# Hybrid block of gated recurrence, Fourier mixing and mixture of experts

A Trainium2 kernel in Tile, and a series of changes to it. Each change is traced through the code, then its result is given.

The kernel normalises and modulates two sequences, projects them with split F32R matmuls, runs a recurrence in both directions beside a Fourier branch, and then routes 256 tokens to 32 experts. For each expert `page4` brings gate, up and down weights into rotating pages, `prep` gathers token columns by one-hot matmuls, `gate_up` and `down` run their matmuls on the tensor engine, and the vector engine adds the result into `x_pg`. Each expert's `down` runs one step late through `pend`, and `further_blocks` handles tokens beyond the capacity of 64. All tiles come from pools with fixed slot counts per tag, and semaphores derived from each tile's recorded accesses order the engines. A closing root-mean-square norm scales `x_pg` and two queues store it.

## The inputs

The reference program's inputs, by name, type and shape:

~~~text
x: float32 [1, 256, 1024]
c: float32 [1, 1024]
ctx: float32 [1, 256, 1024]
c_ctx: float32 [1024]
w_mod: float32 [1, 1024, 6144]
b_mod: float32 [1, 6144]
norm1_g: float32 [1, 1024]
norm2_g: float32 [1, 1024]
w_in: float32 [1, 1024, 5664]
conv_w: float32 [1, 3, 3, 2048]
a_log: float32 [1, 2, 8]
dt_bias: float32 [1, 2, 8]
gdn_norm_g: float32 [1, 128]
w_fourier_out: float32 [1, 512, 1024]
w_gdn_out: float32 [1, 1024, 1024]
w_merge_out: float32 [1, 1024, 1024]
w_router: float32 [1, 1024, 32]
b_router: float32 [1, 32]
w_gate: float32 [1, 32, 1024, 1024]
b_gate: float32 [1, 32, 1024]
w_up: float32 [1, 32, 1024, 1024]
b_up: float32 [1, 32, 1024]
w_down: float32 [1, 32, 1024, 1024]
b_down: float32 [1, 32, 1024]
final_norm_g: float32 [1024]
~~~

## The kernel

This version passes the check below. Parts that the changes do not touch are left out, as marked.

~~~python
from contextlib import ExitStack
from itertools import chain
import numpy as np
import concourse.bass as bass
import concourse.tile as tile
from concourse import mybir
from concourse._compat import with_exitstack
F32 = mybir.dt.float32
F32R = mybir.dt.float32r
U32 = mybir.dt.uint32
I32 = mybir.dt.int32
AF = mybir.ActivationFunctionType
ALU = mybir.AluOpType
AX = mybir.AxisListType
PSUM = bass.MemoryType.PSUM
D = 1024
EPS = 1e-6
DK = 128
NE = 32
CAP = 64
NOV = 15
NPP = 5
NSG = 3
NPP2 = 3
FT = ((1, 1, 0, 0, 1, 0, 0, 0, 0, 0, 0, 1, 1, 0, 0, 0), 3)
MODB = (0, 2, 0, 1, 1, 3, 1, 0, 2, 2, 2, 2)
EP = 1
FP = 1
AG = ((2, 2), (2, 1))
ZV = (0, 0, 1, 0, 0, 0, 0, 0)
NKR = 2
BP = (1, 2)
EN1 = 'GG'
EN2 = 'VV'
NZ = 1
FS = (1, 1, 1, 1, 1, 1, 2, 3, 1, 3, 3, 3, 3, 2, 0, 2)
KOFF, QOFF, VOFF, BOFF, ZOFF, FOFF, GAOFF, GBOFF = 512, 0, 1024, 2048, 2080, 3104, 3616, 4640
_C = {}
# ... lines 39 to 44 left out
NCST = _o
NKEPT, NEARLY = _C["mle"][0], _C["cl"][0]
def _constants():
    a = np.zeros((128, NCST), np.float32)
    def put(n, v):
        o, w = _C[n]
        a[:, o:o + w] = v
# ... lines 52 to 84 left out
def hybrid_block(es: ExitStack, tc: tile.TileContext, cst, x, c, ctx, c_ctx, w_mod, b_mod, norm1_g, norm2_g, w_in,
# ... lines 86 to 88 left out
    V, A, G, PE, SP = nc.vector, nc.scalar, nc.gpsimd, nc.tensor, nc.sync
    mm = PE.matmul
    cp = es.enter_context(tc.tile_pool(name="cp", bufs=1))
    pk = es.enter_context(tc.tile_pool(name="pk", bufs=2))
    pp = es.enter_context(tc.tile_pool(name="pp", bufs=NPP, side="right"))
    t1 = es.enter_context(ExitStack())
    tmp = t1.enter_context(tc.tile_pool(name="tmp", bufs=2))
    ring = es.enter_context(ExitStack())
    sg = ring.enter_context(tc.tile_pool(name="sg", bufs=NSG, side="right"))
    rg = ring.enter_context(tc.tile_pool(name="rg", bufs=3, side="right"))
    ps = t1.enter_context(tc.tile_pool(name="ps", bufs=1, space=PSUM))
    _nb = {"pj": 2, "pf": 2, "sc": 4}
    _tb = {"a": 3, "b": 2, "bv": 2, "rr": 2, "ye": 2, "ff": 3, "mr": 1}
    def P(tag):
        return ps.tile([128, 512], F32, name="ps_" + tag, tag=tag, bufs=_nb[tag])
    def T(tag):
        return tmp.tile([128, 512], F32, name=tag, tag=tag, bufs=_tb[tag])
    def sm(name, *shape):
        return cp.tile([128, *shape], F32, name=name)
    def smt(name, *shape):
        return tmp.tile([128, *shape], F32, name=name, bufs=1)
    def page(name, dtype=F32, tag="sg"):
        return (sg if tag == "sg" else pk).tile([128, 2048], dtype, name=name, tag=tag)
    def pages(name, dtype=F32):
        t_ = pp.tile([128, 4096], dtype, name=name, tag="pp")
        return [t_[:, 0:2048], t_[:, 2048:4096]]
    def load(src, name, tag="sg", t_=None):
        t_ = page(name, tag=tag) if t_ is None else t_
        n = src.shape[1]
        SP.dma_start(out=t_.rearrange("p (a b) -> p a b", a=n), in_=src)
        return t_.rearrange("p (a b) -> p a b", a=n)
    def kview(w):
        return w.rearrange("(k p) n -> p k n", p=128)
    def bc3(ap, a, b):
        return ap.rearrange("p (o n) -> p o n", o=1).broadcast_to([128, a, b])
    last_raw = [None]
    def raw_tile(src):
        r = rg.tile([128, 1024], F32, name="raw", tag="raw", bufs=3)
        last_raw[0] = SP.dma_start(out=r.rearrange("p (k n) -> p k n", k=src.shape[1]), in_=src).ins
        return r
    def wsplit(src, eng, r=None):
        k = src.shape[1]
        r = r or raw_tile(src)
        hi = rg.tile([128, 1024], F32R, name="hi", tag="hi", bufs=3)
        lo = rg.tile([128, 1024], F32R, name="lo", tag="lo", bufs=3)
        A.copy(hi, r)
        eng.tensor_tensor(out=lo, in0=r, in1=hi.bitcast(F32), op=ALU.subtract)
        return [v.rearrange("p (k n) -> p k n", k=k) for v in (hi, lo)]
    def mm3(out_, pairs, start=True, stop=True):
        n = len(pairs)
        for i, ((sh_, sl_), (mh_, ml_)) in enumerate(pairs):
            mm(out_, sh_, mh_, start=start and i == 0, stop=False)
            mm(out_, sh_, ml_, start=False, stop=False)
            mm(out_, sl_, mh_, start=False, stop=stop and i == n - 1)
    xcp = pages("xcp")
    x0_pg = load(x[0].rearrange("(t p) d -> p t d", p=128), "x0_pg", t_=xcp[0])
    ctx_pg = load(ctx[0].rearrange("(t p) d -> p t d", p=128), "ctx_pg", t_=xcp[1])
    cs, cs1 = sm("cs", NKEPT), smt("cs1", NEARLY - NKEPT)
    rows = T("b")
# ... lines 148 to 156 left out
    def C(n):
        o, w = _C[n]
        return cs[:, o:o + w] if o < NKEPT else cs1[:, o - NKEPT:o - NKEPT + w]
    ident = C("ident")
    par32 = (C("ev"), C("od"))
# ... lines 162 to 167 left out
    brb = smt("brb", 32)
    G.dma_start(out=brb, in_=b_router.broadcast_to([128, 32]))
    def wcols(off, n, ks=8, k0=0):
        return kview(w_in[0])[:, k0:k0 + ks, off:off + n]
    wm, kraw = [], []
    for hc in range(2):
        wm.append([w.rearrange("p (k w n) -> p k w n", k=2, w=2) for _ in range(2) for w in pages("wm")])
        for k in range(8):
            SP.dma_start(out=wm[hc][k // 2][:, k % 2],
                         in_=w_mod[0, k * 128:(k + 1) * 128, 0:2048].rearrange("p (w n) -> p w n", w=2)[:, :, 512 * hc:512 * hc + 512])
        if hc == 0:
            SP.dma_start(out=wba, in_=kview(w_in[0])[:, :, BOFF:BOFF + 32])
            kraw = [raw_tile(wcols(KOFF + 128 * h, 128)) for h in range(NKR)]
    SP.dma_start(out=cs1, in_=cst[:, NKEPT:NEARLY])
    SP.dma_start(out=wr, in_=kview(w_router[0]))
    colv, cvw = smt("colv", 40), smt("cvw", 144)
    p = P("sc")
# ... lines 185 to 190 left out
    def cw(tap, j):
        o = tap * 16 + j
        return cvw[:, o:o + 1]
    scT = smt("scT", 8, 32)
    V.memset(scT, 0.0)
    A.activation(scT[:, :, 0:2], colv[:, 0:16].rearrange("p (s k) -> p k s", s=2), AF.Silu)
    sh1, a1 = smt("sh1", 8, 2), smt("a1", 8, 2)
    def mod_a(hc):
        pm = P("sc")
        for k in range(8):
            for j in range(4):
                mm(pm[32 * j:32 * j + 32, 0:256], scT[:, k, :], wm[hc][k // 2][:, k % 2, j // 2, 256 * (j % 2):256 * (j % 2) + 256],
                   start=(k == 0), stop=(k == 7))
        mrow = T("a")
# ... lines 205 to 208 left out
        ptv = pt[:, 0:256].rearrange("p (q w jj m) -> p w jj q m", q=2, w=2, jj=2)
        ks = slice(4 * hc, 4 * hc + 4)
        for w, dst in ((0, sh1), (1, a1)):
            V.tensor_tensor(out=dst[:, ks].rearrange("p (jj q) s -> p jj q s", jj=2), in0=ptv[:, w, :, :, 0:2],
# ... lines 213 to 220 left out
    seqs = (ctx_pg, x0_pg)
    junk = page("junk").rearrange("p (t d) -> p t d", t=2)
    for s in range(2):
        for t in range(2):
            A.activation(junk[:, t, :], seqs[s][:, t, :], AF.Square, accum_out=ss[:, 2 * s + t:2 * s + t + 1])
    V.tensor_scalar(ss, ss, 1.0 / D, EPS, op0=ALU.mult, op1=ALU.add)
    G.tensor_tensor(out=rstd, in0=ss, in1=mh[:, 0:4], op=ALU.pow)
    for s in range(2):
        for t in range(2):
            V.tensor_scalar_mul(seqs[s][:, t, :], seqs[s][:, t, :], rstd[:, 2 * s + t:2 * s + t + 1])
    us = [[v.rearrange("p (k t) -> p k t", k=8) for v in pages(f"u{s}", F32R)] for s in range(2)]
    def u(s, k, c0=0, c1=256):
        return [us[s][q][:, k, c0:c1] for q in range(2)]
    mrow2 = []
    dram = es.enter_context(tc.tile_pool(name="dram", bufs=1, space=bass.MemoryType.DRAM))
    mdram = dram.tile([2, 4, 512], F32, name="mdram")
    def fill_mod():
        for b in range(2):
            o = 2048 + 2048 * b
            mr = T("mr") if b == 0 else sm("mr1", 512)
            V.memset(mr, 0.0)
            G.dma_start(out=mr[0:128:32, :], in_=b_mod[0, o:o + 2048].rearrange("(j n) -> j n", j=4))
# ... lines 243 to 254 left out
            if b == 1:
                V.tensor_tensor(out=mr, in0=mr, in1=nr, op=ALU.mult)
            mrow2.append(mr)
            SP.dma_start(out=mdram[b], in_=mr[0:128:32, :])
    def take(gen, n=1):
        for _ in range(n):
            next(gen, 0)
# ... lines 262 to 315 left out
    for d in range(2):
        r = lg[:, :, 8 * d:8 * d + 8]
        mm(p[:, 32 * d:32 * d + 32], C("mle" if d == 0 else "mge"), r, start=True, stop=True)
        mm(p[:, 64 + 32 * d:96 + 32 * d], C("mgt" if d == 0 else "mlt"), r, start=True, stop=True)
        mm(p[:, 128 + 64 * d:192 + 64 * d], C("par0" if d == 0 else "par1").broadcast_to([128, 128]), lg, start=True, stop=True)
    ex = smt("ex", 256)
    A.activation(ex, p[:, 0:256], AF.Exp)
# ... lines 323 to 325 left out
    def decay(t, d, lhs, col, dst, eng):
        r = T("rr")
        eng.tensor_tensor(out=r.rearrange("p (h n) -> p h n", h=8),
                          in0=lg[:, t, 8 * d:8 * d + 8].rearrange("p (h o) -> p h o", o=1).broadcast_to([128, 8, 64]),
                          in1=bc3(C(col), 8, 64), op=ALU.mult)
        e = P("sc")
        mm(e, C(lhs), r, start=True, stop=True)
        A.activation(dst, e, AF.Exp)
    ah = [v.rearrange("p (m n) -> p m n", n=64) for v in pages("ah")]
    def conv(raw, has_ctx, j, dst):
        w_ = 512 if has_ctx else 256
        o = 256 if has_ctx else 0
        acc = T("a")
        A.activation(acc[:, :w_], raw[:, :w_], AF.Copy, scale=cw(4, j))
        def tap(ov, iv, wap):
            V.scalar_tensor_tensor(out=ov, in0=iv, scalar=wap, in1=ov, op0=ALU.mult, op1=ALU.add)
        if has_ctx:
            tap(acc[:, 1:256], raw[:, 0:255], cw(3, j))
            tap(acc[:, 0:255], raw[:, 1:256], cw(5, j))
        av = acc[:, o:o + 256].rearrange("p (r c) -> p r c", c=64)
        rv = raw[:, o:o + 256].rearrange("p (r c) -> p r c", c=64)
        for dr in (-1, 0, 1):
            for dc in (-1, 0, 1):
                if dr == 0 and dc == 0:
                    continue
                r0, r1 = max(0, -dr), min(4, 4 - dr)
                c0, c1 = max(0, -dc), min(64, 64 - dc)
                tap(av[:, r0:r1, c0:c1], rv[:, r0 + dr:r1 + dr, c0 + dc:c1 + dc], cw((dr + 1) * 3 + dc + 1, j))
        A.activation(dst, acc[:, :w_], AF.Silu)
    def proj(out_, w, s):
        mm3(out_, [((w[0][:, k, :], w[1][:, k, :]), u(s, k)) for k in range(8)])
    E1 = [dict(V=V, G=G)[e] for e in EN1]
    E2 = [dict(V=V, G=G)[e] for e in EN2]
    rE = [v.rearrange("p (t h n) -> p t h n", t=4, h=8) for v in pages("rE")]
    def decay_a():
        for d in range(2):
            r = rE[d]
            for t in range(4):
                E1[d].tensor_tensor(out=r[:, t], in0=lg[:, t, 8 * d:8 * d + 8].rearrange("p (h o) -> p h o", o=1).broadcast_to([128, 8, 64]),
                                        in1=bc3(C(("cgt", "clt")[d]), 8, 64), op=ALU.mult)
            for t in range(4):
                e = P("sc")
                mm(e, C(("mle", "mge")[d]), r[:, t].rearrange("p h n -> p (h n)"), start=True, stop=True)
                A.activation(ah[d][:, 8 * t:8 * t + 8, :].rearrange("p m n -> p (m n)"), e, AF.Exp)
    def beta_a(d):
        for t in range(4):
            av, r = ah[d][:, 8 * t:8 * t + 8, :], rE[d][:, t]
            E2[d].tensor_tensor(out=r, in0=beta[:, t, 8 * d:8 * d + 8].rearrange("p (h o) -> p h o", o=1).broadcast_to([128, 8, 64]),
                                in1=bc3(C(("cgt", "clt")[d]), 8, 64), op=ALU.mult)
            E2[d].tensor_tensor(out=av, in0=av, in1=r, op=ALU.mult)
    if EP < 0:
        decay_a()
    kT = page("kT", tag="pk").rearrange("p (h t) -> p h t", h=4)
    pkk = [P("sc"), P("sc")]
    tt = page("tt").rearrange("p (d i c) -> p d i c", d=2, i=32)
    G.memset(tt.rearrange("p d i c -> p (d i c)"), 0.0)
    G.memset(tt.rearrange("p d i c -> p d (i c)")[:, :, 0:1024:33], 1.0)
    for h in range(4):
        w = wsplit(wcols(KOFF + 128 * h, 128), V, kraw[h] if h < NKR else None)
        p = P("pj")
        for s in range(2):
# ... lines 387 to 414 left out
    def byh(v):
        return v.rearrange("p (t h o) -> p t h o", t=4, o=1).broadcast_to([128, 4, 4, 2])
# ... lines 417 to 423 left out
    def fill_zf():
        for g in range(4):
            p = P("pf")
            for kq in range(2):
                w = wsplit(wcols(ZOFF + 256 * g, 256, 4, 4 * kq), G)
                for t in range(2):
                    mm3(p[:, 256 * t:256 * t + 256],
                        [(u(1, 4 * kq + k, 128 * t, 128 * t + 128), (w[0][:, k, :], w[1][:, k, :])) for k in range(4)], start=(kq == 0 and t == 0), stop=(kq == 1 and t == 1))
            for hh in range(2):
                r = slice(64 * hh, 64 * hh + 64)
                for t in range(2):
                    A.activation(zg[r, t ^ hh, 256 * g:256 * g + 256], p[r, 256 * t:256 * t + 256], AF.Silu)
            yield
        for t in range(2):
            G.tensor_tensor(out=zg[:, t, :].rearrange("p (h n) -> p h n", h=8), in0=zg[:, t, :].rearrange("p (h n) -> p h n", h=8),
                            in1=bc3(gng_b, 8, 128), op=ALU.mult)
        for g2 in range(2):
            p = P("pf")
            for kq in range(2):
                w = wsplit(wcols(FOFF + 256 * g2, 256, 4, 4 * kq), G)
                for t in range(2):
                    mm3(p[:, 256 * t:256 * t + 256],
                        [(u(1, 4 * kq + k, 128 * t, 128 * t + 128), (w[0][:, k, :], w[1][:, k, :])) for k in range(4)], start=(kq == 0 and t == 0), stop=(kq == 1 and t == 1))
            fs = T("ff")
            A.copy(fs, p)
            yield
            for gl in range(2):
                g = 2 * g2 + gl
                p = P("pf")
                for t in range(2):
                    mm(p, fs[:, 256 * t + 128 * gl:256 * t + 128 * gl + 128], dft[:, 512 * t:512 * t + 512], start=(t == 0), stop=(t == 1))
                y1 = T("ff")
                A.copy(y1, p)
                p = P("pf")
                mm(p[:, 0:256], C("cc"), y1[:, 0:256], start=True, stop=False)
                mm(p[:, 0:256], C("sc"), y1[:, 256:512], start=False, stop=True)
                A.copy(zT[:, 0, g, :], p[:, 0:256])
                V.tensor_tensor(out=zT[:, 1, g, :], in0=p[:, 0:256], in1=zT[:, 0, g, :].bitcast(F32), op=ALU.subtract)
                yield
    zg = page("zg").rearrange("p (t n) -> p t n", t=2)
    fz = fill_zf()
    vtok = [v.rearrange("p (t n) -> p t n", t=2) for v in pages("vtok")]
    mix = smt("mix", 4, 8, 8)
    def factors():
        bn, bn2, cf = smt("bn", 2, 4, 8), smt("bn2", 2, 4, 8), smt("cf", 2, 4, 8)
        for d in range(2):
            V.tensor_tensor(out=bn2[:, d].rearrange("p t (h o) -> p t h o", o=2),
                            in0=beta[:, :, 8 * d:8 * d + 8].rearrange("p t (h o) -> p t h o", o=2), in1=byh(nk2), op=ALU.mult)
        nk = smt("nk", 16)
        G.tensor_tensor(out=nk, in0=ssk, in1=mh, op=ALU.pow)
        for d in range(2):
            V.tensor_tensor(out=bn[:, d].rearrange("p t (h o) -> p t h o", o=2),
                            in0=beta[:, :, 8 * d:8 * d + 8].rearrange("p t (h o) -> p t h o", o=2), in1=byh(nk), op=ALU.mult)
        V.scalar_tensor_tensor(out=cf, in0=bn2, scalar=-1.0, in1=egc, op0=ALU.mult, op1=ALU.mult)
        for q, src in enumerate((bn, cf, erest, egc)):
            dv = mix[:, q].rearrange("p (s n) h -> p s n h", s=2)
            sv = [src[:, d].rearrange("p (s t) h -> p s t h", s=2) for d in range(2)]
            G.tensor_copy(dv[0:64, :, 0:4:2, :], sv[0][0:64])
            G.tensor_copy(dv[64:128, :, 1:4:2, :], sv[0][64:128])
            for t in range(2):
                G.tensor_copy(dv[64:128, :, 2 - 2 * t, :], sv[1][64:128, :, t, :])
                G.tensor_copy(dv[0:64, :, 3 - 2 * t, :], sv[1][0:64, :, t, :])
# ... lines 486 to 540 left out
        def gate(b, j, eng):
            w = wsplit(wcols((GAOFF, GBOFF)[b] + 128 * j, 128), eng)
            p = P("pf")
            proj(p[:, 0:256], w, 1)
            A.activation(gab[b][:, j, :], p[:, 0:256], AF.Sigmoid)
# ... lines 546 to 619 left out
    S = o_st = None
    Sp = [v.rearrange("p (d n) -> p d n", d=2) for v in pages("S")]
    fill = chain(fill_q(), fz, fill_gates())
    for s in range(2):
# ... lines 624 to 626 left out
        for n in range(4):
# ... lines 628 to 631 left out
            R = [slice(64 * hf[d], 64 * hf[d] + 64) for d in range(2)]
# ... lines 633 to 635 left out
            for g in range(2):
# ... lines 637 to 682 left out
                if s == 1:
# ... lines 684 to 689 left out
                    if n < 2:
                        A.copy(isb, p)
                    else:
                        V.tensor_tensor(out=isb, in0=p, in1=o_st[:, sl, gs], op=ALU.add)
                    p = P("sc")
                    for kl in range(2):
                        kh = 2 * g + kl
                        for d in range(2):
                            o = (ti[d] - 2) * 128 + 64 * hf[d]
                            mm(p[R[d], 256 * kl:256 * kl + 256], qT[:, kh, o:o + 64], S[:, d, kh * 256:kh * 256 + 256], start=True, stop=True)
                    for hl in range(4):
                        h = 4 * g + hl
                        V.scalar_tensor_tensor(out=o_st[:, sl, h * 128:h * 128 + 128], in0=p[:, hl * 128:hl * 128 + 128],
                                               scalar=mix[:, 3, st, h:h + 1], in1=isb[:, hl * 128:hl * 128 + 128], op0=ALU.mult, op1=ALU.add)
                take(fill, FS[2 * st + g])
            S = Sn
    for _ in fill:
        pass
    ahead, nload, pp2 = [], [0], []
    order = [(w_gate, 0), (w_up, 0)]
    for e in range(NE):
        order += [(w_gate, e + 1), (w_up, e + 1)] if e + 1 < NE else []
        order.append((w_down, e))
    def page4(src):
        r = nload[0] - NPP
        nload[0] += 1
        pool, tag = (pp, "pp") if r < 0 or r % (NPP + NPP2) >= NPP2 else (pp2[0], "pp2")
        t_ = pool.tile([128, 4096], F32, name="we", tag=tag).rearrange("p (k n) -> p k n", k=4)
        SP.dma_start(out=t_, in_=src)
        return t_
    def fetch(n=1):
        for _ in range(n):
            m, i = divmod(nload[0], 2)
            w, e = order[m]
            ahead.append(page4(w[0, e, 512 * i:512 * i + 512, :].rearrange("(p r) n -> p r n", r=4)))
    def wload():
        if len(ahead) < 2:
            fetch(2 - len(ahead))
        r = ahead[:2]
        del ahead[:2]
        return r
    ms = smt("ms", 2, 8)
    ybT = [v.rearrange("p (k c n) -> p k c n", k=8, c=4) for v in pages("ybT", F32R)]
    for sl in (1, 0):
        for h in range(8):
            junk = T("a")
            A.activation(junk[:, 0:128], o_st[:, sl, h * 128:(h + 1) * 128], AF.Square, accum_out=ms[:, sl, h:h + 1])
        msv = ms[:, sl, :].rearrange("p (h o) -> p h o", o=2)
        V.scalar_tensor_tensor(out=msv, in0=msv, scalar=1.0 / DK, in1=epsn[:, sl, :].rearrange("p (h o) -> p h o", o=1).broadcast_to([128, 4, 2]),
# ... lines 739 to 743 left out
        for hq in range(2):
            p = P("sc")
            for hl in range(4):
                h = 4 * hq + hl
                PE.transpose(p[:, hl * 128:(hl + 1) * 128], o_st[:, sl, h * 128:(h + 1) * 128], ident)
            pv = p.rearrange("p (h c n) -> p h c n", h=4, c=2)
            for hh in range(2):
                ck = ((0, 3), (2, 1))[sl][hh]
# ... lines 752 to 766 left out
    def spread(b, j, dst, q):
        q.dma_start(out=dst, in_=mdram[b, j:j + 1, :].broadcast_to([128, 512]))
        return dst
# ... lines 770 to 783 left out
    def logits(g):
        p = P("sc")
        for t in range(2):
            for kl in range(2):
                PE.transpose(p[:, (2 * t + kl) * 128:(2 * t + kl + 1) * 128], h2[:, t, (2 * g + kl) * 128:(2 * g + kl + 1) * 128], ident)
        hT = T("rr")
        A.copy(hT, p)
        for t in range(2):
            for kl in range(2):
                mm(p_l[:, t * 32:t * 32 + 32], hT[:, (2 * t + kl) * 128:(2 * t + kl + 1) * 128], wr[:, 2 * g + kl, :],
                   start=(g == 0 and t == 0 and kl == 0), stop=(g == 3 and t == 1 and kl == 1))
    for g in range(4):
# ... lines 796 to 808 left out
        gsl = slice(256 * g, 256 * g + 256)
        V.tensor_tensor(out=gv, in0=pv, in1=bc3(g1b[g // 2][:, 256 * (g % 2):256 * (g % 2) + 256], 2, 256), op=ALU.mult)
        V.tensor_tensor(out=x_pg[:, :, gsl], in0=x_pg[:, :, gsl], in1=gv, op=ALU.add)
        for t in range(2):
            A.activation(gv[:, t, :], x_pg[:, t, gsl], AF.Square, scale=1.0 / 32.0, accum_out=ss2[:, t, g:g + 1])
        V.tensor_tensor(out=h2[:, :, gsl], in0=x_pg[:, :, gsl], in1=bc3(a2b[g // 2][:, 256 * (g % 2):256 * (g % 2) + 256], 2, 256), op=ALU.mult)
    logits(3)
    ring.close()
    pp2.append(es.enter_context(tc.tile_pool(name="pp2", bufs=NPP2, side="right", reuse_waits="tile")))
    hp = es.enter_context(tc.tile_pool(name="hp", bufs=1, side="right", reuse_waits="tile"))
    h2p = hp.tile([128, 2, 8, 128], F32, name="h2p")
    with tc.issue_after(last_raw[0]):
        fetch(FT[1])
    rs2 = smt("rs2", 2)
    V.tensor_reduce(out=rs2, in_=ss2, axis=AX.X, op=ALU.add)
    V.tensor_scalar_add(rs2, rs2, EPS)
    G.tensor_tensor(out=rs2, in0=rs2, in1=mh[:, 0:2], op=ALU.pow)
    lo, m8, ixf = smt("lo", 2, 32), smt("m8", 2, 8), smt("ixf", 2, 8)
    ix = tmp.tile([128, 2, 8], U32, name="ix", bufs=1)
    et, sw, msk, wt = smt("et", 2, 4), smt("sw", 2), sm("msk", 2, 32), sm("wt", 2, 32)
    iota = C("iota")
    for t in range(2):
        V.scalar_tensor_tensor(out=lo[:, t, :], in0=p_l[:, 32 * t:32 * t + 32], scalar=rs2[:, t:t + 1], in1=brb, op0=ALU.mult, op1=ALU.add)
        V.max(m8[:, t, :], lo[:, t, :])
        V.max_index(ix[:, t, :], m8[:, t, :], lo[:, t, :])
    V.tensor_copy(ixf, ix)
    hot = T("a")[:, 0:256].rearrange("p (t q e) -> p t q e", t=2, q=4)
    V.tensor_tensor(out=hot, in0=iota[:, 0:32].rearrange("p (a b e) -> p a b e", a=1, b=1).broadcast_to([128, 2, 4, 32]),
                    in1=ixf[:, :, 0:4].rearrange("p t (q o) -> p t q o", o=1).broadcast_to([128, 2, 4, 32]), op=ALU.is_equal)
    V.tensor_reduce(out=msk, in_=hot.rearrange("p t q e -> p t e q"), axis=AX.X, op=ALU.add)
    for t in range(2):
        for kq in range(2):
            V.scalar_tensor_tensor(out=h2p[:, t, 4 * kq:4 * kq + 4, :].rearrange("p r c -> p c r"),
                                   in0=h2[:, t, 512 * kq:512 * kq + 512].rearrange("p (c r) -> p c r", r=4), scalar=rs2[:, t:t + 1],
                                   in1=sh2b[kq].rearrange("p (c r) -> p c r", r=4), op0=ALU.mult, op1=ALU.add)
    p = P("sc")
    mm(p[:, 0:32], C("before"), msk[:, 0, :], start=True, stop=True)
    mm(p[:, 32:64], C("before"), msk[:, 1, :], start=True, stop=False)
    mm(p[:, 32:64], C("ones").broadcast_to([128, 128]), msk[:, 0, :], start=False, stop=True)
    posm = sm("posm", 2, 32)
    V.scalar_tensor_tensor(out=posm, in0=p[:, 0:64].rearrange("p (t n) -> p t n", t=2), scalar=1.0, in1=msk, op0=ALU.add, op1=ALU.mult)
# ... lines 850 to 858 left out
    tmp2 = es.enter_context(tc.tile_pool(name="tmp2", bufs=2, reuse_waits="tile"))
    def T(tag, bufs=2, n=512):
        return tmp2.tile([128, n], F32, name=tag, tag=tag, bufs=bufs)
    ps2 = es.enter_context(tc.tile_pool(name="ps2", bufs=1, space=PSUM, reuse_waits="tile"))
    _nb2 = {"gu": 3, "dn": 1, "tp": 2, "st": 2}
    def Q(tag):
        return ps2.tile([128, 512], F32, name="ps_" + tag, tag=tag, bufs=_nb2[tag])
    biasr = tmp2.tile([128, 1024], F32R, name="biasr", bufs=1)
    bdn = T("ov", 1, 1024)
    pick = cp.tile([128, 64], F32R, name="pick")
    half = sm("half", 2)
    def bias_parts():
        braw = T("xg", 2, 1024)
        for b, src in enumerate((b_gate, b_up)):
            for g in range(2):
                for part in range(2):
                    r = slice(64 * g + 32 * part, 64 * g + 32 * part + 32)
                    A.dma_start(out=braw[r, 512 * b:512 * b + 512], in_=src[0, :, 512 * g:512 * g + 512])
# ... lines 877 to 885 left out
    ov_ei = cp.tile([128, NOV], I32, name="ov_ei")
    ov_h, ov_p, ov_w = sm("ov_h", NOV), sm("ov_p", NOV, 2), sm("ov_w", NOV, 2)
    def first_part():
# ... lines 889 to 920 left out
        nov_i = cp.tile([128, 1], I32, name="nov_i")
# ... lines 922 to 942 left out
            V.tensor_tensor(out=sb_, in0=sel, in1=bc3(posm[:, t, :], NOV, 32), op=ALU.mult)
            V.tensor_reduce(out=ov_p[:, :, t], in_=sb_, axis=AX.X, op=ALU.add)
            V.scalar_tensor_tensor(out=ov_p[:, :, t], in0=ov_b, scalar=-float(CAP), in1=ov_p[:, :, t], op0=ALU.mult, op1=ALU.add)
            yield
            V.tensor_tensor(out=sb_, in0=sel, in1=bc3(wt[:, t, :], NOV, 32), op=ALU.mult)
            V.tensor_reduce(out=ov_w[:, :, t], in_=sb_, axis=AX.X, op=ALU.add)
    last_ow, last_xg = [None], [None]
    def prep(pos, wgt, ne):
        n = 64 * ne
        oh = T("oh", 2)
        ohv = oh[:, 0:2 * n].rearrange("p (t e n) -> p t e n", t=2, e=ne)
        V.tensor_tensor(out=ohv, in0=iota.rearrange("p (a b n) -> p a b n", a=1, b=1).broadcast_to([128, 2, ne, 64]),
                        in1=pos.rearrange("p t (e o) -> p t e o", o=1).broadcast_to([128, 2, ne, 64]), op=ALU.is_equal)
        ow = T("ow", 2)
        owv = ow[:, 0:4 * n].rearrange("p (t e b n) -> p t e b n", t=2, e=ne, b=2)
        for b in range(2):
            last_ow[0] = G.tensor_tensor(out=owv[:, :, :, b, :], in0=ohv,
                                         in1=wgt.rearrange("p t (e o) -> p t e o", o=1).broadcast_to([128, 2, ne, 64]), op=ALU.mult).ins
        xg = T("xg", 2, 512 * ne).rearrange("p (k n) -> p k n", k=8)
        for kq in range(2):
            p = Q("tp")
            for kl in range(4):
                k = 4 * kq + kl
                for t in range(2):
                    mm(p[:, kl * n:(kl + 1) * n], h2p[:, t, k, :], oh[:, n * t:n * t + n], start=(t == 0), stop=(t == 1))
            last_xg[0] = A.copy(xg[:, 4 * kq:4 * kq + 4, :], p[:, 0:4 * n].rearrange("p (k n) -> p k n", k=4)).ins
        def weights():
            wT = T("wT", 2, 256 * ne).rearrange("p (e n) -> p e n", e=ne)
            p = Q("tp")
            for e in range(ne):
                for t in range(2):
                    PE.transpose(p[:, (2 * e + t) * 128:(2 * e + t + 1) * 128], ow[:, 2 * n * t + 128 * e:2 * n * t + 128 * e + 128], ident)
            A.copy(wT, p[:, 0:256 * ne].rearrange("p (e n) -> p e n", e=ne))
            return wT
        return xg, weights
    def rowsel(v):
        t_ = tmp2.tile([128, 128], F32R, name="rowsel", bufs=2)
        G.tensor_copy(t_.rearrange("p (g n) -> p g n", g=2), v.broadcast_to([128, 2, 64]))
        return t_
    def gate_up(wgu, xg, oneh):
        pp = []
        for b in range(2):
            p = Q("gu")
            for k in range(8):
                w = wgu[b][k // 4][:, k % 4, :]
                for g in range(2):
                    mm(p[64 * g:64 * g + 64, :], xg[:, k, :], w[:, 512 * g:512 * g + 512], start=(k == 0), stop=False)
            pp.append(p)
        for b in range(2):
            mm(pp[b], oneh, biasr[:, 512 * b:512 * b + 512], start=False, stop=True)
        gt = T("gt", 1)
        V.tensor_scalar_min(gt, pp[0], 7.0)
        sg = T("sg", 1)
        A.activation(sg, gt, AF.Sigmoid, scale=1.702)
        up = T("up", 1)
        V.tensor_scalar(up, pp[1], 7.0, -7.0, op0=ALU.min, op1=ALU.max)
        V.scalar_tensor_tensor(out=up, in0=up, scalar=1.0, in1=gt, op0=ALU.add, op1=ALU.mult)
        G.tensor_tensor(out=up, in0=up, in1=sg, op=ALU.mult)
        return up
    def act_T(up):
        p = Q("tp")
        for q in range(4):
            PE.transpose(p[:, q * 128:(q + 1) * 128], up[:, q::4], ident)
        aT = T("aT", 2).rearrange("p (q n) -> p q n", q=4)
        A.copy(aT, p.rearrange("p (q n) -> p q n", q=4))
        return aT
    def down(wd, aT, wT):
        p = Q("dn")
        for f in range(8):
            w = wd[f // 4][:, f % 4, :]
            for g in range(2):
                mm(p[64 * g:64 * g + 64, :], aT[:, f % 4, 64 * (f // 4):64 * (f // 4) + 64], w[:, 512 * g:512 * g + 512],
                   start=(f == 0), stop=(f == 7))
        ys = T("ys", 2)
        V.tensor_tensor(out=ys, in0=p, in1=g2r, op=ALU.mult)
        for t in range(2):
            for g in range(2):
                p = Q("st")
                mm(p, wT[64 * g:64 * g + 64, t * 128:(t + 1) * 128], ys[64 * g:64 * g + 64, :], start=True, stop=True)
                gsl = slice(512 * g, 512 * g + 512)
                V.tensor_tensor(out=x_pg[:, t, gsl], in0=x_pg[:, t, gsl], in1=p, op=ALU.add)
    def further_blocks():
        with tc.For_i(0, ov["n"]) as i:
            e = nc.values_load(ov_ei[0:1, bass.ds(i, 1)], engines=[mybir.EngineType.SP], min_val=0, max_val=NE - 1)
            cur_ = T("cur", 1, 5)
            V.tensor_copy(cur_[:, 0:2], ov_p[:, bass.ds(i, 1), :].rearrange("p o t -> p (o t)"))
            V.tensor_copy(cur_[:, 2:4], ov_w[:, bass.ds(i, 1), :].rearrange("p o t -> p (o t)"))
            V.tensor_copy(cur_[:, 4:5], ov_h[:, bass.ds(i, 1)])
            def wfetch(w):
                ts = []
                for i in range(2):
                    t_ = pp.tile([128, 4096], F32, name="ovw", tag="pp").rearrange("p (k n) -> p k n", k=4)
                    SP.dma_start(out=t_, in_=w[0, bass.ds(e, 1), 512 * i:512 * i + 512, :].rearrange("o (p r) n -> p (o r) n", r=4))
                    ts.append(t_)
                return ts
            xg, weights = prep(cur_[:, 0:2].rearrange("p (t e) -> p t e", e=1), cur_[:, 2:4].rearrange("p (t e) -> p t e", e=1), 1)
            row = tmp2.tile([128, 2], F32, name="row", bufs=1)
            V.tensor_tensor(out=row, in0=cur_[:, 4:5].broadcast_to([128, 2]), in1=half, op=ALU.mult)
            oneh = rowsel(row.rearrange("p (g o) -> p g o", o=1))
            wgu = [wfetch(w_gate), wfetch(w_up)]
            aT = act_T(gate_up(wgu, xg, oneh))
            down(wfetch(w_down), aT, weights()[:, 0, :])
    def pair(j):
        return prep(posm[:, :, 2 * j:2 * j + 2], wt[:, :, 2 * j:2 * j + 2], 2)
    cur, pend = pair(0), None
    with tc.issue_after(last_xg[0]):
        bias_parts()
    with tc.issue_after(last_xg[0]):
        g2b = [spread(1, 2 + g, tmp2.tile([128, 512], F32, name="g2b", bufs=2), A) for g in range(2)]
    with tc.issue_after(last_ow[0]):
        g2r = tmp2.tile([128, 512], F32, name="g2r", bufs=1)
        for g in range(2):
            G.tensor_copy(g2r[64 * g:64 * g + 64], g2b[g][64 * g:64 * g + 64])
    fp = first_part()
    for e in range(NE):
        el = e % 2
        wgu = [wload(), wload()]
        oneh = rowsel(pick.bitcast(F32).rearrange("p (g e) -> p g e", g=2)[:, :, e:e + 1])
        up = gate_up(wgu, cur[0][:, :, 64 * el:64 * el + 64], oneh)
        if pend:
            down(wload(), *pend)
        if el == 0:
            wT = cur[1]()
        aT = act_T(up)
        if el == 1 and e + 1 < NE:
            cur = pair((e + 1) // 2)
        if e >= 2:
            take(fp)
        pend = (aT, wT[:, el, :])
    for _ in fp:
        pass
    w = wload()
    fng = T("ov", 1, 1024)
    A.dma_start(out=fng, in_=final_norm_g.rearrange("(o n) -> o n", o=1).broadcast_to([128, 1024]))
    down(w, *pend)
    further_blocks()
    ssf, rsf = sm("ssf", 2, 2), sm("rsf", 2)
    for t in range(2):
        for g in range(2):
            junk = T("ys", 2)
            A.activation(junk, x_pg[:, t, 512 * g:512 * g + 512], AF.Square, scale=1.0 / 32.0, accum_out=ssf[:, t, g:g + 1])
        V.tensor_scalar(rsf[:, t:t + 1], ssf[:, t, 0:1], ssf[:, t, 1:2], EPS, op0=ALU.add, op1=ALU.add)
        G.tensor_tensor(out=rsf[:, t:t + 1], in0=rsf[:, t:t + 1], in1=mh[:, 0:1], op=ALU.pow)
        for g in range(2):
            gsl = slice(512 * g, 512 * g + 512)
            V.scalar_tensor_tensor(out=x_pg[:, t, gsl], in0=x_pg[:, t, gsl], scalar=rsf[:, t:t + 1], in1=fng[:, gsl], op0=ALU.mult, op1=ALU.mult)
            (SP, A)[g].dma_start(out=out[0, t * 128:(t + 1) * 128, gsl], in_=x_pg[:, t, gsl])
_INS = ['x', 'c', 'ctx', 'c_ctx', 'w_mod', 'b_mod', 'norm1_g', 'norm2_g', 'w_in', 'conv_w', 'a_log', 'dt_bias', 'gdn_norm_g',
        'w_fourier_out', 'w_gdn_out', 'w_merge_out', 'w_router', 'b_router', 'w_gate', 'b_gate', 'w_up', 'b_up', 'w_down', 'b_down',
        'final_norm_g']
_OUTS = [((1, 256, 1024), 'float32')]
def kernel(**inputs):
# ... lines 1095 to 1098 left out
    from concourse.bass_utils import run_bass_kernel_spmd as _run
    nc = _bacc.Bacc("TRN2", target_bir_lowering=False, num_devices=1)
    arrays, args = {}, []
    for name in ['cst'] + _INS:
        a = _np.ascontiguousarray(_constants() if name == 'cst' else inputs[name])
        arrays[f"in_{name}_dram"] = a
        args.append(nc.dram_tensor(f"in_{name}_dram", a.shape, _mybir.dt.from_np(a.dtype), kind="ExternalInput").ap())
    for i, (shape, dtype) in enumerate(_OUTS):
        dt = _mybir.dt.from_np(_np.dtype(dtype))
        args.append(nc.dram_tensor(f"out_{i}_dram", shape, dt, kind="ExternalOutput").ap())
# ... lines 1109 to 1111 left out
    got = tuple(r.results[0][f"out_{i}_dram"] for i in range(len(_OUTS)))
    return got[0]
~~~

## The check

Each version is built for the chip and then run in the instruction-level simulator with its race detector on. The run must end, and the outputs must be finite and agree with the reference within bounds. A version can fail by a data race (a PSUM bank conflict among them), a semaphore race, a deadlock, NaN or inf, wrong values, a read of memory that it has not written, or a refusal by the build. The simulator fills memory that was never written with NaN and refuses most reads of bytes that still belong to an earlier tile. Tile gives a tile its slot at its first write; tiles of one tag take their slots in the order in which the code first writes them, while other ready work may be reordered; a deadlock over slots is found when the kernel is built.

## Change 1, to the kernel above

~~~diff
--- before.py
+++ after.py
@@ -838,9 +838,8 @@
     V.tensor_reduce(out=msk, in_=hot.rearrange("p t q e -> p t e q"), axis=AX.X, op=ALU.add)
     for t in range(2):
         for kq in range(2):
-            V.scalar_tensor_tensor(out=h2p[:, t, 4 * kq:4 * kq + 4, :].rearrange("p r c -> p c r"),
-                                   in0=h2[:, t, 512 * kq:512 * kq + 512].rearrange("p (c r) -> p c r", r=4), scalar=rs2[:, t:t + 1],
-                                   in1=sh2b[kq].rearrange("p (c r) -> p c r", r=4), op0=ALU.mult, op1=ALU.add)
+            hv = h2[:, t, 512 * kq:512 * kq + 512]
+            V.scalar_tensor_tensor(out=hv, in0=hv, scalar=rs2[:, t:t + 1], in1=sh2b[kq], op0=ALU.mult, op1=ALU.add)
     p = P("sc")
     mm(p[:, 0:32], C("before"), msk[:, 0, :], start=True, stop=True)
     mm(p[:, 32:64], C("before"), msk[:, 1, :], start=True, stop=False)
@@ -946,6 +945,9 @@
             yield
             V.tensor_tensor(out=sb_, in0=sel, in1=bc3(wt[:, t, :], NOV, 32), op=ALU.mult)
             V.tensor_reduce(out=ov_w[:, :, t], in_=sb_, axis=AX.X, op=ALU.add)
+    def rows2(k):
+        o = 256 * (k // 2) + k % 2
+        return slice(o, o + 255, 2)
     last_ow, last_xg = [None], [None]
     def prep(pos, wgt, ne):
         n = 64 * ne
@@ -964,7 +966,7 @@
             for kl in range(4):
                 k = 4 * kq + kl
                 for t in range(2):
-                    mm(p[:, kl * n:(kl + 1) * n], h2p[:, t, k, :], oh[:, n * t:n * t + n], start=(t == 0), stop=(t == 1))
+                    mm(p[:, kl * n:(kl + 1) * n], h2[:, t, rows2(k)], oh[:, n * t:n * t + n], start=(t == 0), stop=(t == 1))
             last_xg[0] = A.copy(xg[:, 4 * kq:4 * kq + 4, :], p[:, 0:4 * n].rearrange("p (k n) -> p k n", k=4)).ins
         def weights():
             wT = T("wT", 2, 256 * ne).rearrange("p (e n) -> p e n", e=ne)
~~~

The change scales h2 in place instead of writing h2p, and prep now reads stride-two slices of h2 chosen by rows2. Two things are to be checked: whether rows2(k) picks the rows of h2 that page k of the loaded w_gate and w_up holds on each partition, and whether h2 keeps its memory until the last prep, that of further_blocks, has read it.

`page4` loads `w[0, e, 512 * i:512 * i + 512, :]` through `rearrange("(p r) n -> p r n", r=4)`, so partition p of entry r holds weight row 512·i + 4p + r. `gate_up` pairs `xg[:, k, :]` with `wgu[b][k // 4][:, k % 4, :]`, which is row 512·(k // 4) + 4p + k % 4. In `prep` the stationary operand is `h2[:, t, rows2(k)]`, and its p-th column becomes partition p of `xg`. That column is 256·(k // 2) + k % 2 + 2p.

For k = 0, p = 1 this gives column 2 against weight row 4. For k = 2, p = 0 it gives 256 against 2. In each step the two agree on one partition of 128: p = 0 for k = 0, 1, 4, 5 and p = 127 for the others. `wfetch` uses the same split by four, so `further_blocks` is mispaired too.

For the lifetime, each `prep` read is an accessor of `h2`, and a release depends on all accessors. The bytes read are intact, but they multiply the wrong weight rows. The gate and up sums of the gathered tokens are finite and wrong, and they reach `x_pg`.

Verdict: it gives wrong values.

Result: the version gave wrong values.

~~~text
output 0 (1, 256, 1024): relative error 1.137e+00 (under 2e-2 is asked for); farthest at (0, 45, 256): 6.831948280334473 for -5.026176929473877
~~~

## Change 2, to the kernel above

~~~diff
--- before.py
+++ after.py
@@ -715,7 +715,11 @@
         nload[0] += 1
         pool, tag = (pp, "pp") if r < 0 or r % (NPP + NPP2) >= NPP2 else (pp2[0], "pp2")
         t_ = pool.tile([128, 4096], F32, name="we", tag=tag).rearrange("p (k n) -> p k n", k=4)
-        SP.dma_start(out=t_, in_=src)
+        if nload[0] < 6 * NE:
+            SP.dma_start(out=t_, in_=src)
+        else:
+            for k in range(4):
+                SP.dma_start(out=t_[:, k:k + 1, :], in_=src[:, k:k + 1, :])
         return t_
     def fetch(n=1):
         for _ in range(n):
@@ -1021,6 +1025,31 @@
                 mm(p, wT[64 * g:64 * g + 64, t * 128:(t + 1) * 128], ys[64 * g:64 * g + 64, :], start=True, stop=True)
                 gsl = slice(512 * g, 512 * g + 512)
                 V.tensor_tensor(out=x_pg[:, t, gsl], in0=x_pg[:, t, gsl], in1=p, op=ALU.add)
+    def down_last(wd, aT, wT):
+        ph = [Q("gu"), Q("gu")]
+        pv = [p[:, 0:256] for p in ph]
+        def part(n, f):
+            for g in range(2):
+                mm(pv[n][64 * g:64 * g + 64, :], aT[:, f % 4, 64 * (f // 4):64 * (f // 4) + 64],
+                   wd[f // 4][:, f % 4, 512 * g + 256 * n:512 * g + 256 * n + 256], start=(f == 0), stop=(f == 7))
+        for f in range(7):
+            for n in range(2):
+                part(n, f)
+        ys = T("ys", 2)
+        ps_ = [[Q("st"), Q("st")], [Q("dn"), Q("gu")]]
+        def scatter(n):
+            for g in range(2):
+                for t in range(2):
+                    mm(ps_[n][g][:, 256 * t:256 * t + 256], wT[64 * g:64 * g + 64, t * 128:(t + 1) * 128],
+                       ys[64 * g:64 * g + 64, 256 * n:256 * n + 256], start=True, stop=True)
+            for g in range(2):
+                xv = x_pg[:, :, 512 * g + 256 * n:512 * g + 256 * n + 256]
+                V.tensor_tensor(out=xv, in0=xv, in1=ps_[n][g].rearrange("p (t m) -> p t m", t=2), op=ALU.add)
+        for n in range(2):
+            part(n, 7)
+            V.tensor_tensor(out=ys[:, 256 * n:256 * n + 256], in0=pv[n], in1=g2r[:, 256 * n:256 * n + 256], op=ALU.mult)
+        for n in range(2):
+            scatter(n)
     def further_blocks():
         with tc.For_i(0, ov["n"]) as i:
             e = nc.values_load(ov_ei[0:1, bass.ds(i, 1)], engines=[mybir.EngineType.SP], min_val=0, max_val=NE - 1)
@@ -1074,13 +1103,13 @@
     w = wload()
     fng = T("ov", 1, 1024)
     A.dma_start(out=fng, in_=final_norm_g.rearrange("(o n) -> o n", o=1).broadcast_to([128, 1024]))
-    down(w, *pend)
+    down_last(w, *pend)
     further_blocks()
     ssf, rsf = sm("ssf", 2, 2), sm("rsf", 2)
     for t in range(2):
-        for g in range(2):
-            junk = T("ys", 2)
-            A.activation(junk, x_pg[:, t, 512 * g:512 * g + 512], AF.Square, scale=1.0 / 32.0, accum_out=ssf[:, t, g:g + 1])
+        A.activation(T("ys", 2), x_pg[:, t, 0:512], AF.Square, scale=1.0 / 32.0, accum_out=ssf[:, t, 0:1])
+        V.scalar_tensor_tensor(out=T("oh", 2), in0=x_pg[:, t, 512:1024], scalar=1.0 / D, in1=x_pg[:, t, 512:1024], op0=ALU.mult, op1=ALU.mult,
+                               accum_out=ssf[:, t, 1:2])
         V.tensor_scalar(rsf[:, t:t + 1], ssf[:, t, 0:1], ssf[:, t, 1:2], EPS, op0=ALU.add, op1=ALU.add)
         G.tensor_tensor(out=rsf[:, t:t + 1], in0=rsf[:, t:t + 1], in1=mh[:, 0:1], op=ALU.pow)
         for g in range(2):
~~~

The change loads the last weight page in four pieces, runs the last down projection as column halves in down_last, and moves half of the closing square sums to the vector engine. Two things are to be checked: whether the "gu", "st" and "dn" tiles of down_last get slots in their first-write order, and whether accum_out leaves the scaled square sum of columns 512 to 1023 in ssf.

`_nb2` gives "gu" three banks, "st" two and "dn" one. The "gu" tiles of `down_last` are first written as `ph[0]`, `ph[1]`, then `ps_[1][1]` in `scatter(1)`: three tiles for three slots. Earlier holders are released by the vector reads in `gate_up`; "st" and "dn" are released by the adds and the `ys` product of the previous `down`. Every wait points to earlier code, so the slots come free.

Within `scatter` a bank `ps_[n][g]` sees one g only. The Trainium skill (PSUM) forbids different row tiles on one bank at once; here both matmuls start at partition 64·g and fill separate 256-column halves. The second `start=True` clears bits, not data.

`V.scalar_tensor_tensor` forms (x · 1/1024) · x over `x_pg[:, t, 512:1024]` and accumulates the 512 results into `ssf[:, t, 1:2]`. The activation squares x/32, the same factor, over columns 0 to 511. `V.tensor_scalar` reads both columns and therefore waits for both. Only page 192 = `6 * NE` is split, and its four pieces cover it.

Verdict: it passes the check.

Result: the version passed the check.

## Change 3, on top of change 2

~~~diff
--- before.py
+++ after.py
@@ -708,18 +708,14 @@
     ahead, nload, pp2 = [], [0], []
     order = [(w_gate, 0), (w_up, 0)]
     for e in range(NE):
-        order += [(w_gate, e + 1), (w_up, e + 1)] if e + 1 < NE else []
-        order.append((w_down, e))
+        nxt = [(w_gate, e + 1), (w_up, e + 1)] if e + 1 < NE else []
+        order += [(w_down, e)] + nxt if e == NE - 2 else nxt + [(w_down, e)]
     def page4(src):
         r = nload[0] - NPP
         nload[0] += 1
         pool, tag = (pp, "pp") if r < 0 or r % (NPP + NPP2) >= NPP2 else (pp2[0], "pp2")
         t_ = pool.tile([128, 4096], F32, name="we", tag=tag).rearrange("p (k n) -> p k n", k=4)
-        if nload[0] < 6 * NE:
-            SP.dma_start(out=t_, in_=src)
-        else:
-            for k in range(4):
-                SP.dma_start(out=t_[:, k:k + 1, :], in_=src[:, k:k + 1, :])
+        SP.dma_start(out=t_, in_=src)
         return t_
     def fetch(n=1):
         for _ in range(n):
@@ -983,7 +979,7 @@
         t_ = tmp2.tile([128, 128], F32R, name="rowsel", bufs=2)
         G.tensor_copy(t_.rearrange("p (g n) -> p g n", g=2), v.broadcast_to([128, 2, 64]))
         return t_
-    def gate_up(wgu, xg, oneh):
+    def gate_up(wgu, xg, oneh, last=False):
         pp = []
         for b in range(2):
             p = Q("gu")
@@ -992,8 +988,8 @@
                 for g in range(2):
                     mm(p[64 * g:64 * g + 64, :], xg[:, k, :], w[:, 512 * g:512 * g + 512], start=(k == 0), stop=False)
             pp.append(p)
-        for b in range(2):
-            mm(pp[b], oneh, biasr[:, 512 * b:512 * b + 512], start=False, stop=True)
+            for c in ((b,) if last else (0, 1) if b else ()):
+                mm(pp[c], oneh, biasr[:, 512 * c:512 * c + 512], start=False, stop=True)
         gt = T("gt", 1)
         V.tensor_scalar_min(gt, pp[0], 7.0)
         sg = T("sg", 1)
@@ -1001,7 +997,7 @@
         up = T("up", 1)
         V.tensor_scalar(up, pp[1], 7.0, -7.0, op0=ALU.min, op1=ALU.max)
         V.scalar_tensor_tensor(out=up, in0=up, scalar=1.0, in1=gt, op0=ALU.add, op1=ALU.mult)
-        G.tensor_tensor(out=up, in0=up, in1=sg, op=ALU.mult)
+        (V if last else G).tensor_tensor(out=up, in0=up, in1=sg, op=ALU.mult)
         return up
     def act_T(up):
         p = Q("tp")
@@ -1032,7 +1028,7 @@
             for g in range(2):
                 mm(pv[n][64 * g:64 * g + 64, :], aT[:, f % 4, 64 * (f // 4):64 * (f // 4) + 64],
                    wd[f // 4][:, f % 4, 512 * g + 256 * n:512 * g + 256 * n + 256], start=(f == 0), stop=(f == 7))
-        for f in range(7):
+        for f in range(4):
             for n in range(2):
                 part(n, f)
         ys = T("ys", 2)
@@ -1046,7 +1042,8 @@
                 xv = x_pg[:, :, 512 * g + 256 * n:512 * g + 256 * n + 256]
                 V.tensor_tensor(out=xv, in0=xv, in1=ps_[n][g].rearrange("p (t m) -> p t m", t=2), op=ALU.add)
         for n in range(2):
-            part(n, 7)
+            for f in range(4, 8):
+                part(n, f)
             V.tensor_tensor(out=ys[:, 256 * n:256 * n + 256], in0=pv[n], in1=g2r[:, 256 * n:256 * n + 256], op=ALU.mult)
         for n in range(2):
             scatter(n)
@@ -1085,10 +1082,12 @@
     fp = first_part()
     for e in range(NE):
         el = e % 2
+        if e == NE - 1:
+            down(wload(), *pend)
         wgu = [wload(), wload()]
         oneh = rowsel(pick.bitcast(F32).rearrange("p (g e) -> p g e", g=2)[:, :, e:e + 1])
-        up = gate_up(wgu, cur[0][:, :, 64 * el:64 * el + 64], oneh)
-        if pend:
+        up = gate_up(wgu, cur[0][:, :, 64 * el:64 * el + 64], oneh, e == NE - 1)
+        if pend and e < NE - 1:
             down(wload(), *pend)
         if el == 0:
             wT = cur[1]()
~~~

The change runs the second-to-last expert's down before the last expert's gate_up, reorders the loads, regroups the matmuls of gate_up and down_last, and loads the last page whole. Two things are to be checked: whether the pages wload returns follow order exactly as the loop consumes them, and whether each "gu" group receives its biasr matmul once, after all its k steps, in every call of gate_up.

`order` starts with gate and up of expert 0. Up to e = 29 it gains gate and up of e + 1, then down of e. At e = 30 it gains down 30, gate 31, up 31, and at e = 31 `nxt` is empty and down 31 closes it: 96 entries. The loop asks for gate e, up e, down e − 1 through e = 30, then down 30, gate 31, up 31; `w = wload()` after the loop asks for down 31. `fetch` appends in that order and `wload` removes two from the front, so requests and pages agree. The early `down` uses the `pend` of expert 30, and `e < NE - 1` prevents a second use.

In `gate_up` with `last` false, which includes `further_blocks`, the tuple is `()` at b = 0 and `(0, 1)` at b = 1. With `last` true it is `(0,)`, then `(1,)`. Each `pp[c]` thus gets one `biasr` matmul, after its 16 matmuls of eight k and two g.

`pp[0]` and `pp[1]` occupy different banks, so the start of one clears no bits of the other. `down_last` likewise gives each `pv[n]` f = 0 to 3, then 4 to 7, once each.

Verdict: it passes the check.

Result: the version passed the check.

## Change 4, on top of change 3

~~~diff
--- before.py
+++ after.py
@@ -1102,13 +1102,13 @@
     w = wload()
     fng = T("ov", 1, 1024)
     A.dma_start(out=fng, in_=final_norm_g.rearrange("(o n) -> o n", o=1).broadcast_to([128, 1024]))
-    down_last(w, *pend)
+    down(w, *pend)
     further_blocks()
     ssf, rsf = sm("ssf", 2, 2), sm("rsf", 2)
     for t in range(2):
-        A.activation(T("ys", 2), x_pg[:, t, 0:512], AF.Square, scale=1.0 / 32.0, accum_out=ssf[:, t, 0:1])
-        V.scalar_tensor_tensor(out=T("oh", 2), in0=x_pg[:, t, 512:1024], scalar=1.0 / D, in1=x_pg[:, t, 512:1024], op0=ALU.mult, op1=ALU.mult,
-                               accum_out=ssf[:, t, 1:2])
+        for g in range(2):
+            junk = T("ys", 2)
+            A.activation(junk, x_pg[:, t, 512 * g:512 * g + 512], AF.Square, scale=1.0 / 32.0, accum_out=ssf[:, t, g:g + 1])
         V.tensor_scalar(rsf[:, t:t + 1], ssf[:, t, 0:1], ssf[:, t, 1:2], EPS, op0=ALU.add, op1=ALU.add)
         G.tensor_tensor(out=rsf[:, t:t + 1], in0=rsf[:, t:t + 1], in1=mh[:, 0:1], op=ALU.pow)
         for g in range(2):
~~~

The change calls down instead of down_last for the last expert and computes both halves of the closing square sums on the scalar engine. Two things are to be checked: whether w and pend hold the last expert's w_down pages, aT and wT when down reads them, and whether both columns of ssf hold the mean-square share of the finished x_pg before rsf is formed.

Of the 96 entries of `order` the loop consumes 95, in order, and the remaining one is `(w_down, 31)`; `w = wload()` takes its two pages. The iteration e = 31 passes expert 30's `pend` to its early `down`, then ends with `pend = (aT, wT[:, el, :])`. There `aT` is expert 31's transpose, el is 1, and `wT` was made at e = 30 for the pair 30 and 31. `down` therefore reads matching operands. Its four "st" tiles share two slots, the third waiting for the first add into `x_pg`, and each tile is written by one matmul with one g.

Each of the four activations squares x/32 over 512 columns, with its own `ssf[:, t, g:g + 1]`. By the Trainium skill (ScalarE activation tables) the accumulator output adds the results along the free dimension, so each column holds the sum of x²/1024, and `D` is 1024.

`down` and `further_blocks` add into `x_pg` earlier in the code, so these reads wait for their writes. `V.tensor_scalar` reads both columns before forming `rsf`. `junk` rotates through two "ys" slots and nothing reads it.

Verdict: it passes the check.

Result: the version passed the check.
